# Order of the Pool engine's work in the output-projection stage: tag setup, clearing of the first expert row buffers and zeroing of the odd accumulator

A Trainium2 kernel in raw Bass, reviewed for correctness before it was run.

## The reference

~~~python
import math
import jax, jax.numpy as jnp
from jax import lax
import numpy as np
D_MODEL = 1024
BATCH = 1
SEQ = 512
DEPTH = 1
CHUNK = 64
PLE_DIM = 256
SG_BLOCK = 128
SG_GROUPS = 4
SG_WIDTH = 512
SG_GROUP_CH = SG_WIDTH // SG_GROUPS
SB_HEADS = 8
SB_HEAD_DIM = 64
SB_WIDTH = SB_HEADS * SB_HEAD_DIM
SB_QBLOCK = 128
IN_SIZES = (SG_WIDTH, SG_WIDTH, SB_WIDTH, SB_WIDTH, SB_WIDTH, D_MODEL, D_MODEL)
IN_PROJ_WIDTH = 2 * SG_WIDTH + 3 * SB_WIDTH + 2 * D_MODEL
IN_SPLITS = (SG_WIDTH, 2 * SG_WIDTH, 2 * SG_WIDTH + SB_WIDTH, 2 * SG_WIDTH + 2 * SB_WIDTH,
             2 * SG_WIDTH + 3 * SB_WIDTH, 2 * SG_WIDTH + 3 * SB_WIDTH + D_MODEL)
N_EXPERTS = 64
N_GROUPS = 8
TOPK_GROUPS = 4
TOP_K = 8
EXPERT_FF = 256
SHARED_FF = 256
ROUTED_SCALE = 2.5
MOE_BLOCK = 128
LN_EPS = 1e-5
DEEPNORM_ALPHA = (2.0 * DEPTH) ** 0.25
DEEPNORM_BETA = (8.0 * DEPTH) ** -0.25
kernel_name = "hybrid_sgmlp_stickbreak_moe_deepnorm"
def layer_norm(x, g, b):
    xf = x.astype(jnp.float32)
    mu = jnp.mean(xf, axis=-1, keepdims=True)
    xc = xf - mu
    var = jnp.mean(jnp.square(xc), axis=-1, keepdims=True)
    y = xc * lax.rsqrt(var + LN_EPS)
    return (y * g.astype(jnp.float32) + b.astype(jnp.float32)).astype(x.dtype)
def spatial_gating(u, v, ln_g, ln_b, w_s, b_s):
    bsz, seq, _ = u.shape
    nb = seq // SG_BLOCK
    v = layer_norm(v, ln_g, ln_b).reshape(bsz, nb, SG_BLOCK, SG_GROUPS, SG_GROUP_CH)
    pos = jnp.arange(SG_BLOCK)
    mask = (pos[None, :] // CHUNK) <= (pos[:, None] // CHUNK)
    w = jnp.where(mask[None], w_s, jnp.zeros_like(w_s))
    s = jnp.einsum('gij,bnjgc->bnigc', w, v) + b_s.T[None, None, :, :, None]
    return u * s.reshape(bsz, seq, SG_WIDTH)
def stick_breaking_attention(q, k, v):
    bsz, seq, _, _ = q.shape
    q = q.transpose(0, 2, 1, 3)
    k = k.transpose(0, 2, 1, 3)
    v = v.transpose(0, 2, 1, 3)
    scale = 1.0 / math.sqrt(SB_HEAD_DIM)
    outs = []
    for blk in range(seq // SB_QBLOCK):
        lo = blk * SB_QBLOCK
        hi = lo + SB_QBLOCK
        z = jnp.einsum('bhqd,bhkd->bhqk', q[:, :, lo:hi], k[:, :, :hi]).astype(jnp.float32) * scale
        t_idx = lo + jnp.arange(SB_QBLOCK)[:, None]
        s_idx = jnp.arange(hi)[None, :]
        causal = s_idx < t_idx
        log_1m = jnp.where(causal, jax.nn.log_sigmoid(-z), 0.0)
        tail = lax.cumsum(log_1m, axis=3, reverse=True) - log_1m
        a = jnp.where(causal, jnp.exp(jax.nn.log_sigmoid(z) + tail), 0.0)
        outs.append(jnp.einsum('bhqk,bhkd->bhqd', a.astype(v.dtype), v[:, :, :hi]))
    o = jnp.concatenate(outs, axis=2)
    return o.transpose(0, 2, 1, 3).reshape(bsz, seq, SB_WIDTH)
def moe_ffn(x, router_w, router_bias, w_gate, w_up, w_down, sh_gate, sh_up, sh_down):
    bsz, seq, dm = x.shape
    n_tok = bsz * seq
    xf = x.reshape(n_tok, dm)
    scores = jax.nn.sigmoid((xf @ router_w).astype(jnp.float32))
    sel = scores + router_bias.astype(jnp.float32)
    grp = jnp.sum(lax.top_k(sel.reshape(n_tok, N_GROUPS, N_EXPERTS // N_GROUPS), 2)[0], axis=-1)
    _, gidx = lax.top_k(grp, TOPK_GROUPS)
    gmask = jnp.any(gidx[:, :, None] == jnp.arange(N_GROUPS)[None, None, :], axis=1)
    emask = jnp.repeat(gmask, N_EXPERTS // N_GROUPS, axis=1)
    _, eidx = lax.top_k(jnp.where(emask, sel, -jnp.inf), TOP_K)
    wsel = jnp.take_along_axis(scores, eidx, axis=1)
    wsel = wsel / jnp.sum(wsel, axis=-1, keepdims=True) * ROUTED_SCALE
    n_assign = n_tok * TOP_K
    flat_e = eidx.reshape(n_assign).astype(jnp.int32)
    flat_tok = jnp.repeat(jnp.arange(n_tok, dtype=jnp.int32), TOP_K)
    flat_w = wsel.reshape(n_assign)
    order = jnp.argsort(flat_e)
    sorted_e = flat_e[order]
    counts = jnp.bincount(flat_e, length=N_EXPERTS).astype(jnp.int32)
    starts = jnp.cumsum(counts) - counts
    padded = (counts + MOE_BLOCK - 1) // MOE_BLOCK * MOE_BLOCK
    pad_ends = jnp.cumsum(padded)
    pad_starts = pad_ends - padded
    dest = pad_starts[sorted_e] + jnp.arange(n_assign, dtype=jnp.int32) - starts[sorted_e]
    n_blocks = n_assign // MOE_BLOCK + N_EXPERTS
    n_rows = n_blocks * MOE_BLOCK
    row_tok = jnp.full((n_rows,), n_tok, jnp.int32).at[dest].set(flat_tok[order])
    row_w = jnp.zeros((n_rows,), jnp.float32).at[dest].set(flat_w[order])
    block_e = jnp.minimum(jnp.searchsorted(pad_ends, jnp.arange(n_blocks, dtype=jnp.int32) * MOE_BLOCK,
                                           side='right'), N_EXPERTS - 1)
    x_pad = jnp.concatenate([xf, jnp.zeros((1, dm), xf.dtype)], axis=0)
    def expert_block(args):
        tok, e = args
        xb = x_pad[tok]
        hb = jax.nn.silu(xb @ w_gate[e]) * (xb @ w_up[e])
        return hb @ w_down[e]
    yb = lax.map(expert_block, (row_tok.reshape(n_blocks, MOE_BLOCK), block_e))
    yb = yb.reshape(n_rows, dm) * row_w[:, None].astype(yb.dtype)
    routed = jax.ops.segment_sum(yb, row_tok, num_segments=n_tok + 1)[:n_tok]
    shared = (jax.nn.silu(xf @ sh_gate) * (xf @ sh_up)) @ sh_down
    return (routed + shared).reshape(bsz, seq, dm)
def setup_inputs(seed: int = 0) -> dict:
    key = jax.random.key(seed)
    ks = jax.random.split(key, 26)
    L = DEPTH
    D = D_MODEL
    def nrm(k, shape, scale):
        return jax.random.normal(k, shape, jnp.float32) * scale
    return {
        "x": nrm(ks[0], (BATCH, SEQ, D), 1.0),
        "p": nrm(ks[1], (DEPTH, BATCH, SEQ, PLE_DIM), 1.0),
        "ln_in_g": 1.0 + nrm(ks[2], (D,), 0.02),
        "ln_in_b": nrm(ks[3], (D,), 0.02),
        "w_in": nrm(ks[4], (L, D, IN_PROJ_WIDTH), D ** -0.5),
        "sg_ln_g": 1.0 + nrm(ks[5], (L, SG_WIDTH), 0.02),
        "sg_ln_b": nrm(ks[6], (L, SG_WIDTH), 0.02),
        "sg_w_s": nrm(ks[7], (L, SG_GROUPS, SG_BLOCK, SG_BLOCK), SG_BLOCK ** -0.5),
        "sg_b_s": 1.0 + nrm(ks[8], (L, SG_GROUPS, SG_BLOCK), 0.1),
        "w_branch_a": nrm(ks[9], (L, SG_WIDTH, D), SG_WIDTH ** -0.5),
        "w_branch_b": nrm(ks[10], (L, SB_WIDTH, D), SB_WIDTH ** -0.5),
        "w_out": nrm(ks[11], (L, D, D), D ** -0.5 * DEEPNORM_BETA),
        "ln1_g": 1.0 + nrm(ks[12], (L, D), 0.02),
        "ln1_b": nrm(ks[13], (L, D), 0.02),
        "router_w": nrm(ks[14], (L, D, N_EXPERTS), D ** -0.5),
        "router_bias": nrm(ks[15], (L, N_EXPERTS), 0.01),
        "moe_w_gate": nrm(ks[16], (L, N_EXPERTS, D, EXPERT_FF), D ** -0.5),
        "moe_w_up": nrm(ks[17], (L, N_EXPERTS, D, EXPERT_FF), D ** -0.5),
        "moe_w_down": nrm(ks[18], (L, N_EXPERTS, EXPERT_FF, D), EXPERT_FF ** -0.5 * DEEPNORM_BETA),
        "sh_w_gate": nrm(ks[19], (L, D, SHARED_FF), D ** -0.5),
        "sh_w_up": nrm(ks[20], (L, D, SHARED_FF), D ** -0.5),
        "sh_w_down": nrm(ks[21], (L, SHARED_FF, D), SHARED_FF ** -0.5 * DEEPNORM_BETA),
        "ple_w_proj": nrm(ks[22], (L, PLE_DIM, D), PLE_DIM ** -0.5 * DEEPNORM_BETA),
        "ple_w_gate": nrm(ks[23], (L, D, D), D ** -0.5),
        "ln2_g": 1.0 + nrm(ks[24], (L, D), 0.02),
        "ln2_b": nrm(ks[25], (L, D), 0.02),
    }
def reference(x, p, ln_in_g, ln_in_b, w_in, sg_ln_g, sg_ln_b, sg_w_s, sg_b_s, w_branch_a, w_branch_b,
              w_out, ln1_g, ln1_b, router_w, router_bias, moe_w_gate, moe_w_up, moe_w_down,
              sh_w_gate, sh_w_up, sh_w_down, ple_w_proj, ple_w_gate, ln2_g, ln2_b):
    bsz, seq, _ = x.shape
    h = layer_norm(x, ln_in_g, ln_in_b)
    for i in range(DEPTH):
        proj = h @ w_in[i]
        u, v_sg, q, k, v_sb, g_a, g_b = jnp.split(proj, IN_SPLITS, axis=-1)
        y_a = spatial_gating(jax.nn.gelu(u), jax.nn.gelu(v_sg), sg_ln_g[i], sg_ln_b[i], sg_w_s[i], sg_b_s[i])
        y_b = stick_breaking_attention(q.reshape(bsz, seq, SB_HEADS, SB_HEAD_DIM),
                                       k.reshape(bsz, seq, SB_HEADS, SB_HEAD_DIM),
                                       v_sb.reshape(bsz, seq, SB_HEADS, SB_HEAD_DIM))
        merged = jax.nn.sigmoid(g_a) * (y_a @ w_branch_a[i]) + jax.nn.sigmoid(g_b) * (y_b @ w_branch_b[i])
        h = layer_norm(DEEPNORM_ALPHA * h + merged @ w_out[i], ln1_g[i], ln1_b[i])
        r = DEEPNORM_ALPHA * h + moe_ffn(h, router_w[i], router_bias[i], moe_w_gate[i], moe_w_up[i],
                                         moe_w_down[i], sh_w_gate[i], sh_w_up[i], sh_w_down[i])
        r = r + jax.nn.sigmoid(r @ ple_w_gate[i]) * (p[i] @ ple_w_proj[i])
        h = layer_norm(r, ln2_g[i], ln2_b[i])
    return h
_drawn_inputs = setup_inputs
def setup_inputs(seed=0):
    import zlib
    import numpy as np
    out = dict(_drawn_inputs(seed))
    spreads = {}
    factors = {'sg_ln_g': 3.49, 'sg_ln_b': 3.434, 'ln2_g': 2.854, 'ln2_b': 2.807}
    for name, (base, spread) in spreads.items():
        noise = np.random.default_rng([zlib.crc32(name.encode()), seed]).standard_normal(out[name].shape)
        drawn = base * np.exp(spread * noise) if base else spread * noise
        out[name] = __import__('jax').numpy.asarray(drawn.astype(out[name].dtype))
    for name, factor in factors.items():
        out[name] = (out[name] * factor).astype(out[name].dtype)
    return out
~~~

## The kernel before

This version failed with a data race:

~~~text
RaceCondition: Single-core race (core 0)
WRITE(xg0_133) without proper synchronization with prior op READ(merged_lo_63) which is PE instruction #1501, but this WRITE is only synchronized with PE instructions through #1486.
Prior Instruction I-2540 :  PE Matmult out=[dt.float32@ps_set+3584:[[4096, 128], [1, 512]]] in=[dt.float32r@w_hi_50_set+6144:[[8192, 128], [1, 512]], dt.float32r@merged_lo_63_set+2304:[[4096, 128], [1, 128]]] start_tensor_calc=False stop_tensor_calc=False tile_size=(128, 128) tile_position=(0, 0) 
Current Instruction I-9762 :  PL Memset out=[dt.float32@xg0_133_set:[[1024, 128], [1, 1024]]] mode=Const constant=0  update:S[moe_cleared]++1
~~~

Parts that the change does not touch are left out, as marked.

~~~python
from contextlib import ExitStack
from dataclasses import dataclass
import concourse.bass as bass
from concourse import mybir
P = 128
D = 1024
SEQ = 512
NT = SEQ // P
KD = D // P
SG = 512
SGG = 4
HEADS = 8
HD = 64
NE = 64
NGRP = 8
FF = 256
PLE = 256
LN_EPS = 1e-5
ALPHA = 2.0 ** 0.25
ROUTED_SCALE = 2.5
SLOTS = 128
FAR = 4096.0
HC = 2048
NSPLIT = 4
NRAW = 2
DENSE_PIECES = 26
# ... lines 27 to 31 left out
ALU = mybir.AluOpType
ACT = mybir.ActivationFunctionType
AX = mybir.AxisListType.X
KB = 1024
# ... lines 36 to 169 left out
class NormSemaphores:
    def __init__(self, nc, ctx):
        def sem(name):
            return ctx.enter_context(nc.semaphore(f"norm_{name}"))
# ... lines 174 to 181 left out
class RowNorm:
    SPREAD = 5
# ... lines 184 to 307 left out
class WeightRing:
    def __init__(self, nc, m, ctx, tag, pieces, raw):
        self.nc, self.m, self.pieces, self.raw = nc, m, pieces, raw
        self.slots = len(raw)
        self.loaded = [ctx.enter_context(nc.semaphore(f"{tag}_loaded{i}")) for i in range(self.slots)]
        self.hi_split = ctx.enter_context(nc.semaphore(f"{tag}_hi_split"))
        self.lo_split = ctx.enter_context(nc.semaphore(f"{tag}_lo_split"))
        self.half_loaded, self.half_hi, self.half_lo = (ctx.enter_context(nc.semaphore(f"{tag}_half_{kind}"))
# ... lines 316 to 377 left out
class FirstExperts:
    def __init__(self, nc, m, ctx, a, acc_odd_dram):
        def sem(name):
            return ctx.enter_context(nc.semaphore(f"moe_{name}"))
# ... lines 382 to 389 left out
    def load_gate_up(self, sp, x):
        self.load_half(sp, x, 0)
        self.load_half(sp, x, 1)
    def clear(self, pool, q):
        self.nc.gpsimd.memset(self.m.xg[q][:], 0.0).then_inc(self.cleared, 1)
    def store_zeros(self, pool):
        pool.wait_ge(self.cleared, 1)
        for t in range(NT):
            self.nc.gpsimd.dma_start(self.acc_odd[t * P:(t + 1) * P, :], self.m.xg[0][:]).then_inc(self.put[1], 16)
class MergedParts:
    def __init__(self, nc, m, ctx):
        self.nc, self.m = nc, m
        self.hi_done, self.lo_done, self.rows_in = (
            ctx.enter_context(nc.semaphore(f"merged_{n}")) for n in ("hi_done", "lo_done", "rows_in"))
# ... lines 404 to 411 left out
def mix_stage(nc, m, ps, stack, norm_semaphores, a, h0, ring, merged_parts, CAP):
    MAIN, SIDE, Z, TURN, YB = (0, 1), 2, (3, 4), (5, 6), 7
    SGT = 3
    FIRST_UNITS = (0, 1, 2, 7)
    NPAIRS = NT * HEADS // 2
    def sem(name):
        return stack.enter_context(nc.semaphore(f"mix_{name}"))
# ... lines 419 to 436 left out
    SPLIT_AFTER_PAIR = {6: (14,), 7: (15,), 8: (16,), 14: (17,), 15: (18, 19)}
    SPLIT_AFTER_GATE = {10: (20,), 11: (21,), 12: (22,), 14: (23,)}
# ... lines 439 to 764 left out
        norm.low_part(dve, 0)
        ring.split_lo_half(dve, 1)
        rows_statistics(1)
        norm.finish_on_vector(dve, 1)
        ring.split_lo(dve, 1)
        norm.low_part(dve, 1)
        rows_statistics(2)
        norm.finish_on_vector(dve, 2)
        rows_statistics(3)
        norm.low_part(dve, 2)
        norm.finish_on_vector(dve, 3)
        norm.low_part(dve, 3)
        for i in range(2, 6):
            ring.split_lo(dve, i)
        dve.wait_ge(sg_turned, 1)
        chained(nc.vector.tensor_copy(m.sg_wT[:], ps[:, SGT].rearrange("p (g n) -> p g n", n=P)))
        nc.vector.memset(m.sg_wT[HD:P, :, 0:HD], 0.0).then_inc(sg_w_ready, 1)
        for t in range(NT):
            v = m.v[:, t]
            dve.wait_ge(gelu_out, t + 1)
            chained(nc.vector.bn_stats(m.stats[:, t, 0], v))
            nc.vector.bn_aggr(m.mv[:, t], m.stats[:, t, 0:1]).then_inc(v_moments, 1)
            if t >= 2:
                ring.split_lo(dve, 4 + t)
        for t in range(NT):
            dve.wait_ge(v_rooted, t + 1)
            scale_and_shift(nc, m, chained, t).then_inc(v_stats, 1)
        for t in range(NT):
            v = m.v[:, t]
            dve.wait_ge(v_scaled, t + 1)
            chained(nc.vector.tensor_tensor(v, v, m.sg_g[:], ALU.mult))
            nc.vector.tensor_tensor(v, v, m.sg_bb[:], ALU.add).then_inc(v_normed, 1)
        def copy_out(u, dst):
            dve.wait_ge(projected, u + 1)
            nc.vector.tensor_copy(dst, ps[:, MAIN[u % 2]]).then_inc(copied, 1)
        def gate_u(t):
            dve.wait_ge(gelu_out, 8)
            dve.wait_ge(gated, t + 1)
            mixed, y = m.gate[:, t % 2], m.uT[:, :, t * P:(t + 1) * P]
            chained(nc.vector.tensor_tensor(mixed, ps[:, Z[t % 2]], m.sg_b[:], ALU.add))
            nc.vector.tensor_tensor(y, y, mixed.rearrange("p (g i) -> p g i", i=P), ALU.mult).then_inc(ya_ready, 1)
        def low_ya(t):
            dve.wait_ge(ya_hi, t + 1)
            nc.vector.tensor_tensor(m.yaT_lo[:, :, t * P:(t + 1) * P], m.uT[:, :, t * P:(t + 1) * P],
                                    m.yaT_hi[:, :, t * P:(t + 1) * P].bitcast(F32),
                                    ALU.subtract).then_inc(ya_lo, 1)
        for f in range(4):
            copy_out(8 + f, m.qT[:, f])
        gate_u(0)
        gate_u(1)
        ring.split_lo(dve, 8)
        copy_out(12, m.kT[:, 0])
        gate_u(2)
        ring.split_lo(dve, 9)
        copy_out(13, m.kT[:, 1])
        gate_u(3)
        copy_out(14, m.kT[:, 2])
        low_ya(0)
        low_ya(1)
        ring.split_lo(dve, 10)
        copy_out(15, m.kT[:, 3])
        low_ya(2)
        low_ya(3)
        ring.split_lo(dve, 11)
        for t in range(NT):
            copy_out(16 + t, m.vsb[:, t])
        ring.split_lo(dve, 12)
        ring.split_lo(dve, 13)
        for b in range(2):
            last = nc.vector.memset(m.stick[:, b, P:SEQ + 1:P], 1.0)
        chained(last)
        def merge(g):
            j, f = divmod(g, 4)
            rows = m.merged[:, 4 * (j % 2) + f]
            dve.wait_ge(gate_ready, g + 1)
            dve.wait_ge(branch_sum, g + 1)
            gate = m.gate[:, g % 2]
            if j < 2:
                nc.vector.tensor_tensor(rows, gate, ps[:, SIDE], ALU.mult).then_inc(merged, 1)
            else:
                chained(nc.vector.tensor_tensor(gate, gate, ps[:, SIDE], ALU.mult))
                nc.vector.tensor_tensor(rows, rows, gate, ALU.add).then_inc(merged, 1)
        def low_yb(qb):
            dve.wait_ge(yb_hi, qb + 1)
            nc.vector.tensor_tensor(m.ybT_lo[:, :, qb * P:(qb + 1) * P], turned_view(YB),
                                    m.ybT_hi[:, :, qb * P:(qb + 1) * P].bitcast(F32),
                                    ALU.subtract).then_inc(yb_lo, 1)
        for p in range(NPAIRS + 1):
            if block_done(p) is not None:
                low_yb(block_done(p))
            if p < NPAIRS:
                for s in (2 * p, 2 * p + 1):
                    n = width(s)
                    b = s % 2
                    dve.wait_ge(sig_ready, s + 1)
                    chained(nc.vector.tensor_tensor_scan(m.stick[:, b, 0:n][:, ::-1], m.sig_neg[:, b, 0:n][:, ::-1],
                                                         m.sig_neg[:, b, 0:n][:, ::-1], 1.0, ALU.mult, ALU.bypass))
                    nc.vector.tensor_tensor(m.sig_pos[s % 4][:, 0:n], m.sig_pos[s % 4][:, 0:n],
                                            m.stick[:, b, 1:n + 1], ALU.mult).then_inc(a_ready, 1)
            if p % 2 == 0 and p >= 2:
                merge(p // 2 - 1)
            for i in SPLIT_AFTER_PAIR.get(p, ()):
                ring.split_lo(dve, i)
        low_yb(NT - 1)
        for g in range(8, 16):
            merge(g)
            merged_parts.low_part(dve, g - 8)
            for i in SPLIT_AFTER_GATE.get(g, ()):
                ring.split_lo(dve, i)
        ring.split_lo(dve, 24)
    return Stage(sync, tensor, scalar, vector, gpsimd)
def out_stage(nc, m, ps, stack, norm_semaphores, a, h0, h1, ring, merged_parts, routing, early):
    MAIN = (7, 2)
    FIRST = DENSE_PIECES - 4
    def sem(name):
        return stack.enter_context(nc.semaphore(f"out_{name}"))
    summed, added = sem("summed"), sem("added")
    for half in range(2):
        ring.freed[FIRST + half], ring.freed[FIRST + 2 + half] = (summed, 2 * NT - 1), (summed, 2 * NT)
    norm = RowNorm(nc, m, ps, norm_semaphores, banks=(0,))
    routing.rows_stored = (norm_semaphores.rows_out, 16 * (norm.before + NT))
    routing.row_norm, routing.products_done = norm, (summed, 2 * NT)
    def sync(sp):
        routing.load_router(sp)
        sp.wait_ge(*ring.freed[FIRST - 1])
        norm.load_affine(sp, a["ln1_g"][0], a["ln1_b"][0])
        early.load_half(sp, Expert(0, 0, 0), 0)
        ring.load(sp, FIRST + 4)
        ring.load(sp, FIRST + 5)
        for t in range(NT):
            if t == NT - 1:
                sp.wait_ge(summed, 2 * NT)
                early.load_half(sp, Expert(0, 0, 0), 1)
                sp.wait_ge(ring.lo_split, FIRST + 6)
                routing.load_down(sp)
            norm.store(sp, t, h1)
        early.load_gate_up(sp, Expert(0, 0, 1))
    def tensor(pe):
        for u in range(2 * NT):
            t, c = divmod(u, 2)
            if u >= 2:
                pe.wait_ge(added, u - 1)
            for kk in range(KD):
                i = FIRST + 2 * c + kk // 4
                if t == 0 and kk % 4 == 0:
                    ring.ready(pe, i)
                if u == 0:
                    pe.wait_ge(merged_parts.lo_done, kk + 1)
                last = product3(nc, ps[:, MAIN[u % 2]], m.merged_hi[:, kk, t * P:(t + 1) * P],
                                m.merged_lo[:, kk, t * P:(t + 1) * P], ring.hi(i)[:, kk % 4],
                                ring.lo(i)[:, kk % 4], kk == 0, kk == KD - 1)
            last.then_inc(summed, 1)
            if c == 1 and t >= 1:
                norm.turn(pe, t - 1)
        pe.wait_ge(norm_semaphores.lo_done, norm.before + 2)
        routing.gate_up(pe, 0)
        norm.turn(pe, NT - 1)
        routing.gate_up(pe, 1, 0, 4)
        pe.wait_ge(norm_semaphores.lo_done, norm.before + NT)
    def scalar(act):
        ring.split_hi(act, FIRST + 3)
        for t in range(NT):
            if t == NT - 1:
                routing.split_router_high(act)
                ring.split_hi(act, FIRST + 4)
                ring.split_hi(act, FIRST + 5)
            if t >= 1:
                norm.high_part(act, t - 1)
            norm.deviate(act, t)
            if t < NT - 1:
                norm.centre(act, t)
    def vector(dve):
        ring.split_lo(dve, FIRST + 3)
        dve.wait_ge(merged_parts.rows_in, 16 * NT)
        for t in range(NT):
            for c in range(2):
                u = 2 * t + c
                if u == 2 * NT - 2:
                    routing.split_router_low(dve)
                if u == 2 * NT - 1:
                    ring.split_lo(dve, FIRST + 4)
                    ring.split_lo(dve, FIRST + 5)
                dve.wait_ge(summed, u + 1)
                row = m.x[:, t, c * 512:(c + 1) * 512]
                last = nc.vector.scalar_tensor_tensor(out=row, in0=row, scalar=ALPHA, in1=ps[:, MAIN[u % 2]],
                                                      op0=ALU.mult, op1=ALU.add).then_inc(added, 1)
                dve.wait_ge(added, u + 1)
                norm.half_statistics(dve, t, c)
            if t == NT - 1:
                norm.finish_on_vector(dve, t)
            else:
                norm.finish(dve, t)
            if t >= 1:
                norm.low_part(dve, t - 1)
            if t < NT - 1:
                norm.gain(dve, t)
    def gpsimd(pool):
        for t in range(NT - 1):
            norm.shift(pool, t)
            if t == 1:
                early.clear(pool, 0)
                early.store_zeros(pool)
                early.clear(pool, 1)
                routing.set_tags(pool)
    return Stage(sync, tensor, scalar, vector, gpsimd)
class Routing:
    LOGIT, SCORE, MAIN, POS = 0, 3, (5, 6, 1, 2), 7
    TURN, SUM = (4, 0), (5, 1, 5, 5)
    ADDED = (0, 0, 1, 3)
    ALL = slice(NT * NE, (NT + 1) * NE)
    GU_PIECE = DENSE_PIECES
    def __init__(self, nc, m, ps, ctx, a, ring, acc_dram, acc_odd_dram):
        def sem(name):
            return ctx.enter_context(nc.semaphore(f"route_{name}"))
        self.nc, self.m, self.ps, self.a, self.ring = nc, m, ps, a, ring
        self.acc, self.acc_odd = acc_dram, acc_odd_dram
        self.router_in, self.down_in = sem("router_in"), sem("down_in")
        self.router_hi, self.router_split, self.logits, self.logits_out, self.logits_turned, self.scored = (
            sem("router_hi"), sem("router_split"), sem("logits"), sem("logits_out"), sem("logits_turned"), sem("scored"))
        self.picked, self.counted, self.peak_ready = sem("picked"), sem("counted"), sem("peak_ready")
        self.weighed = sem("weighed")
        self.gu_sum, self.silu_out, self.h_ready = sem("gu_sum"), sem("silu_out"), sem("h_ready")
        self.turned, self.hT_ready, self.summed, self.acc_ready = (sem("turned"), sem("hT_ready"), sem("summed"),
                                                                   sem("acc_ready"))
        self.chain, self.index_base, self.rows_out = sem("chain"), sem("index_base"), sem("rows_out")
        self.links = 0
    def load_router(self, sp):
        m, a = self.m, self.a
        sp.dma_start(m.router[:], a["router_w"][0].rearrange("(p k) n -> p k n", p=P)).then_inc(self.router_in, 16)
        sp.dma_start(m.r_bias[:], a["router_bias"][0].partition_broadcast(P)).then_inc(self.router_in, 16)
    def load_down(self, sp):
        sp.dma_start(self.m.sh_down[:], self.a["sh_w_down"][0].rearrange("(p j) n -> p (j n)", p=P)) \
          .then_inc(self.down_in, 16)
    def set_tags(self, pool):
        nc, m = self.nc, self.m
        for t in range(NT):
            nc.gpsimd.memset(m.tags[:, t, :, 0:1], float(t * P))
            nc.gpsimd.iota(m.tags[:, t, :, 1:2], pattern=[[0, NE], [0, 1]], base=0, channel_multiplier=1,
                           allow_small_or_imprecise_dtypes=True)
            last = nc.gpsimd.memset(m.tags[:, t, :, 2:3], -FAR)
        last.then_inc(self.index_base, 1)
    def score(self, pe):
        nc, m, ps = self.nc, self.m, self.ps
        pe.wait_ge(self.router_split, 1)
        for k in range(KD):
            last = product3(nc, ps[0:NE, self.LOGIT], m.r_hi[:, k], m.r_lo[:, k], m.act_hi[:, k], m.act_lo[:, k],
                            k == 0, k == KD - 1)
        last.then_inc(self.logits, 1)
    def turn_scores(self, pe):
        nc, m, ps = self.nc, self.m, self.ps
        pe.wait_ge(self.logits_out, 1)
        for t in range(NT):
            last = nc.tensor.transpose(ps[:, self.SCORE, t * NE:(t + 1) * NE], m.logit[0:NE, t * P:(t + 1) * P],
                                       m.ident[0:NE, 0:NE])
        last.then_inc(self.logits_turned, 1)
    def gate_up(self, pe, t, begin=0, end=KD):
        nc, m, ps, ring = self.nc, self.m, self.ps, self.ring
        for kk in range(begin, end):
            i = self.GU_PIECE + kk // 4
            if t == 0 and kk % 4 == 0:
                ring.ready(pe, i)
            last = product3(nc, ps[:, self.MAIN[t]], m.act_hi[:, kk, t * P:(t + 1) * P],
                            m.act_lo[:, kk, t * P:(t + 1) * P], ring.hi(i)[:, kk % 4],
                            ring.lo(i)[:, kk % 4], kk == 0, kk == KD - 1)
        if end == KD:
            last.then_inc(self.gu_sum, 1)
    def count(self, pe):
        nc, m, ps = self.nc, self.m, self.ps
        pe.wait_ge(self.picked, 1)
        for t in range(NT):
            for o in range(t + 1):
                nc.tensor.matmul(ps[:, self.POS, t * NE:(t + 1) * NE], m.ones_bf[:] if o < t else m.earlier_bf[:],
                                 m.pick_bf[:, o], start=(o == 0), stop=(o == t))
        for o in range(NT):
            last = nc.tensor.matmul(ps[:, self.POS, self.ALL], m.ones_bf[:], m.pick_bf[:, o],
                                    start=(o == 0), stop=(o == NT - 1))
        last.then_inc(self.counted, 1)
    def turn_h(self, pe, t):
        nc, m, ps = self.nc, self.m, self.ps
        pe.wait_ge(self.h_ready, t + 1)
        if t >= 2:
            pe.wait_ge(self.hT_ready, t - 1)
        elif self.TURN[t] == self.LOGIT:
            pe.wait_ge(self.logits_out, 1)
        for j in range(2):
            last = nc.tensor.transpose(ps[:, self.TURN[t % 2], j * P:(j + 1) * P], m.sh_h[:, t, j::2], m.ident[:])
        last.then_inc(self.turned, 1)
    def down(self, pe, t):
        nc, m, ps = self.nc, self.m, self.ps
        if t == 0:
            pe.wait_ge(self.down_in, 16)
        pe.wait_ge(self.hT_ready, t + 1)
        if t >= 2:
            pe.wait_ge(self.acc_ready, self.ADDED[t])
        else:
            pe.wait_ge(self.h_ready, 2 * t + 2)
        for c in range(2):
            for j in range(2):
                last = nc.tensor.matmul(ps[:, self.SUM[t] + c], m.sh_hT[:, j, t * P:(t + 1) * P],
                                        m.sh_down[:, j * D + c * 512:j * D + (c + 1) * 512],
                                        start=(j == 0), stop=(j == 1))
        last.then_inc(self.summed, 1)
    def store_rows(self, act, t):
        act.wait_ge(self.acc_ready, t + 1)
        if t == 2:
            act.wait_ge(self.rows_out, 16 * 2)
        act.dma_start(self.acc[t * P:(t + 1) * P, :], self.m.x[:, t]).then_inc(self.rows_out, 16)
    def split_router_high(self, act):
        act.wait_ge(self.router_in, 32)
        self.nc.scalar.activation(self.m.r_hi[:], self.m.router[:], ACT.Copy).then_inc(self.router_hi, 1)
    def sigmoid(self, act):
        act.wait_ge(self.logits_turned, 1)
        self.nc.scalar.activation(self.m.score[:],
                                  self.ps[:, self.SCORE, 0:NT * NE].rearrange("p (t e) -> p t e", e=NE),
                                  ACT.Sigmoid).then_inc(self.scored, 1)
    def silu(self, act, t):
        act.wait_ge(self.gu_sum, t + 1)
        self.nc.scalar.activation(self.m.sh_h[:, t], self.ps[:, self.MAIN[t], 0:FF],
                                  ACT.Silu).then_inc(self.silu_out, 1)
    def copy_hT(self, act, t):
        act.wait_ge(self.turned, t + 1)
        self.nc.scalar.activation(self.m.sh_hT[:, :, t * P:(t + 1) * P],
                                  self.ps[:, self.TURN[t % 2], 0:2 * P].rearrange("p (j n) -> p j n", n=P),
                                  ACT.Copy).then_inc(self.hT_ready, 1)
    def chained(self, dve, ins):
        self.links += 1
        ins.then_inc(self.chain, 1)
        dve.wait_ge(self.chain, self.links)
    def split_router_low(self, dve):
        m = self.m
        dve.wait_ge(self.router_hi, 1)
        self.nc.vector.tensor_tensor(m.r_lo[:], m.router[:], m.r_hi[:].bitcast(F32),
                                     ALU.subtract).then_inc(self.router_split, 1)
    def copy_logits(self, dve):
        nc, m = self.nc, self.m
        dve.wait_ge(self.logits, 1)
        nc.vector.tensor_copy(m.logit[0:NE, :], self.ps[0:NE, self.LOGIT]).then_inc(self.logits_out, 1)
    def pick(self, dve):
        nc, m = self.nc, self.m
        def chained(ins):
            self.chained(dve, ins)
        dve.wait_ge(self.scored, 1)
        chained(nc.vector.tensor_tensor(m.sel[:], m.score[:], m.r_bias[:].unsqueeze(1).to_broadcast([P, NT, NE]),
                                        ALU.add))
        for t in range(NT):
            for q in range(NGRP):
                last = nc.vector.max(out=m.top[:, t, q], in_=m.sel[:, t, q * 8:(q + 1) * 8])
        chained(last)
        chained(nc.vector.tensor_tensor(m.grp[:], m.top[:, :, :, 0], m.top[:, :, :, 1], ALU.add))
        for t in range(NT):
            mine = m.grp[:, t].unsqueeze(2).to_broadcast([P, NGRP, NGRP])
            other = m.grp[:, t].unsqueeze(1).to_broadcast([P, NGRP, NGRP])
            nc.vector.tensor_tensor(m.beats[:, t], other, mine, ALU.is_gt)
            last = nc.vector.tensor_tensor(m.ties[:, t], other, mine, ALU.is_equal)
        chained(last)
        for t in range(NT):
            last = nc.vector.tensor_tensor(m.ties[:, t], m.ties[:, t], m.lower_grp[:], ALU.mult)
        chained(last)
        chained(nc.vector.tensor_tensor(m.beats[:], m.beats[:], m.ties[:], ALU.add))
        chained(nc.vector.tensor_reduce(m.rank[:].rearrange("p t g -> p (t g)"),
                                        m.beats[:].rearrange("p t g o -> p (t g) o"), AX, ALU.add))
        chained(nc.vector.tensor_scalar(m.rank[:], m.rank[:], 3.5, -1e30, ALU.is_gt, ALU.mult))
        chained(nc.vector.tensor_tensor(m.sel[:].rearrange("p t (g e) -> p (t g) e", e=8),
                                        m.sel[:].rearrange("p t (g e) -> p (t g) e", e=8),
                                        m.rank[:].rearrange("p t g -> p (t g)").unsqueeze(2)
                                        .to_broadcast([P, NT * NGRP, 8]), ALU.add))
        for t in range(NT):
            last = nc.vector.max(out=m.top8[:, t], in_=m.sel[:, t])
        chained(last)
        for t in range(NT):
            last = nc.vector.match_replace(out=m.rest[:, t], in_to_replace=m.top8[:, t], in_values=m.sel[:, t],
                                           imm_value=-3e38)
        chained(last)
        chained(nc.vector.tensor_scalar(m.rest[:], m.rest[:], -2e38, None, ALU.is_lt))
        nc.vector.tensor_copy(m.pick_bf[:], m.rest[:]).then_inc(self.picked, 1)
    def weigh(self, dve):
        nc, m = self.nc, self.m
        def chained(ins):
            self.chained(dve, ins)
        chained(nc.vector.tensor_tensor(m.score[:], m.score[:], m.rest[:], ALU.mult))
        chained(nc.vector.tensor_reduce(m.den[:], m.score[:], AX, ALU.add))
        chained(nc.vector.reciprocal(m.den[:], m.den[:]))
        for t in range(NT):
            last = nc.vector.tensor_scalar(m.score[:, t], m.score[:, t], m.den[:, t:t + 1], ROUTED_SCALE,
                                           ALU.mult, ALU.mult)
        chained(last)
        dve.wait_ge(self.index_base, 1)
        for part in range(3):
            tag = m.tags[:, :, :, 3 + part]
            chained(nc.vector.tensor_copy(tag, m.score[:]))
            if part < 2:
                chained(nc.vector.tensor_tensor(m.score[:], m.score[:], tag, ALU.subtract))
        dve.sem_inc(self.weighed, 1)
    def place(self, dve):
        nc, m, ps = self.nc, self.m, self.ps
        self.chained(dve, nc.vector.tensor_scalar(m.sel[:], m.rest[:], -FAR, FAR, ALU.mult, ALU.add))
        dve.wait_ge(self.counted, 1)
        nc.vector.tensor_tensor(m.slot_of[:], m.sel[:],
                                ps[:, self.POS, 0:NT * NE].rearrange("p (t e) -> p t e", e=NE), ALU.add)
        self.chained(dve, nc.vector.tensor_reduce(m.peak[:], ps[:, self.POS, self.ALL], AX, ALU.max))
        nc.vector.tensor_copy(m.peak_i[:], m.peak[:]).then_inc(self.peak_ready, 1)
        dve.wait_ge(self.peak_ready, 1)
    def times_up(self, dve, t):
        dve.wait_ge(self.silu_out, t + 1)
        self.nc.vector.tensor_tensor(self.m.sh_h[:, t], self.m.sh_h[:, t], self.ps[:, self.MAIN[t], FF:2 * FF],
                                     ALU.mult).then_inc(self.h_ready, 1)
    def add_rows(self, dve, t):
        m, b = self.m, self.SUM[t]
        dve.wait_ge(self.summed, t + 1)
        rows = m.x[:, t].rearrange("p (c n) -> p c n", n=512)
        self.nc.vector.scalar_tensor_tensor(out=rows, in0=rows, scalar=ALPHA, in1=self.ps[:, b:b + 2],
                                            op0=ALU.mult, op1=ALU.add).then_inc(self.acc_ready, 1)
def experts_stage(nc, m, ps, stack, a, h1, acc_dram, acc_odd_dram, CAP, early, routing, embedding):
    GU, HT, XT, Y, TAGS = (0, 1), 2, 3, 5, 7
    ROW_COLS, WEIGHT_COLS = 384, 416
    LEAD = 2
    LEAD4 = 4
    ROUNDS = -(-SEQ // CAP)
    QUADS = NE // 4
    ZEROS = (0, NT)
    w_down = a["moe_w_down"][0]
    def sem(name):
        return stack.enter_context(nc.semaphore(f"moe_{name}"))
    gu_in, put, cleared = early.gu_in, early.put, early.cleared
    dn_in = [sem(f"dn_in{b}") for b in range(2)]
    dn_end = [sem(f"dn_end{b}") for b in range(2)]
# ... lines 1191 to 1227 left out
    def sync(sp):
        def load_gate_up(x):
            for half in range(2):
                sp.wait_ge(gu_lo, 2 * x.it + half - 4 + 1 + 2 * LEAD)
                early.load_half(sp, x, half)
        def load_down(x, at):
            if at in (-2, -1):
# ... lines 1235 to 1614 left out
    def gpsimd(pool):
# ... lines 1616 to 1652 left out
        pool.wait_ge(*routing.rows_stored)
        early.clear(pool, 2)
        early.clear(pool, 3)
        for q in range(4):
            gather(Expert(0, 0, q))
        rounds(pool, body, embedding.gpsimd)
    return Stage(sync, tensor, scalar, vector, gpsimd, prime)
class Embedding:
    MAIN, TURN, PT = (0, 1), (3, 5), (7, 0)
    def __init__(self, nc, m, ps, ctx, norm_semaphores, a, acc_dram, acc_odd_dram, out):
        def sem(name):
            return ctx.enter_context(nc.semaphore(f"ple_{name}"))
# ... lines 1665 to 1672 left out
        self.row_sum, self.turned, self.hi_done, self.lo_done = (sem("row_sum"), sem("turned"), sem("hi_done"),
                                                                 sem("lo_done"))
        self.summed, self.gate_ready, self.gate_used, self.added = (sem("summed"), sem("gate_ready"),
                                                                    sem("gate_used"), sem("added"))
    def begin(self):
# ... lines 1678 to 1719 left out
    def tensor(self, pe):
# ... lines 1721 to 1743 left out
        for u in range(2 * NT):
# ... lines 1745 to 1749 left out
            if u == 0:
# ... lines 1751 to 1760 left out
                for kk in range(KD):
                    last = nc.tensor.matmul(ps[:, MAIN[0]], m.act_lo[:, kk, 0:P], ring.hi(kk // 4)[:, kk % 4],
                                            start=False, stop=(kk == KD - 1))
                last.then_inc(self.summed, 1)
                turn(1)
                continue
            if c == 0:
                pe.wait_ge(self.lo_done, t + 1)
            for kk in range(KD):
# ... lines 1770 to 1772 left out
                last = product3(nc, ps[:, MAIN[c]], m.act_hi[:, kk, t * P:(t + 1) * P],
                                m.act_lo[:, kk, t * P:(t + 1) * P], ring.hi(i)[:, kk % 4],
                                ring.lo(i)[:, kk % 4], kk == 0, kk == KD - 1)
            last.then_inc(self.summed, 1)
            if c == 0 and t + 1 < NT:
                turn(t + 1)
    def scalar(self, act):
# ... lines 1780 to 1802 left out
        for t in range(NT):
            for u in (2 * t, 2 * t + 1):
                act.wait_ge(self.summed, u + 1)
                if u >= 2:
                    act.wait_ge(self.added, u - 1)
# ... lines 1808 to 1858 left out
def encoder_block(nc, a, out, CAP=SLOTS):
    h0 = nc.dram_tensor("h0_rows", [SEQ, D], F32, kind="Internal").ap()
    h1 = nc.dram_tensor("h1_rows", [SEQ, D], F32, kind="Internal").ap()
    acc_dram = nc.dram_tensor("residual_rows", [SEQ, D], F32, kind="Internal").ap()
    acc_odd_dram = nc.dram_tensor("odd_rows", [SEQ, D], F32, kind="Internal").ap()
    m = Memory(nc, (nc.sbuf_base + 31) // 32 * 32, CAP)
    with ExitStack() as ctx:
        ps = ctx.enter_context(nc.psum_tensor("ps", [P, 8, 512], F32))
        norm = NormSemaphores(nc, ctx)
        ring = WeightRing(nc, m, ctx, "dense", dense_pieces(a), [m.raw[:, i] for i in range(NRAW)])
        merged_parts = MergedParts(nc, m, ctx)
        early = FirstExperts(nc, m, ctx, a, acc_odd_dram)
        routing = Routing(nc, m, ps, ctx, a, ring, acc_dram, acc_odd_dram)
        embedding = Embedding(nc, m, ps, ctx, norm, a, acc_dram, acc_odd_dram, out[0])
        mix = mix_stage(nc, m, ps, ctx, norm, a, h0, ring, merged_parts, CAP)
        out_rows = out_stage(nc, m, ps, ctx, norm, a, h0, h1, ring, merged_parts, routing, early)
        experts = experts_stage(nc, m, ps, ctx, a, h1, acc_dram, acc_odd_dram, CAP, early, routing, embedding)
        block = ctx.enter_context(nc.Block())
        @block.sync
# ... lines 1878 to 1902 left out
_INS = ["x", "p", "ln_in_g", "ln_in_b", "w_in", "sg_ln_g", "sg_ln_b", "sg_w_s", "sg_b_s", "w_branch_a", "w_branch_b",
        "w_out", "ln1_g", "ln1_b", "router_w", "router_bias", "moe_w_gate", "moe_w_up", "moe_w_down", "sh_w_gate",
        "sh_w_up", "sh_w_down", "ple_w_proj", "ple_w_gate", "ln2_g", "ln2_b"]
def kernel(**inputs):
# ... lines 1907 to 1912 left out
    for name in _INS:
        v = _np.ascontiguousarray(inputs[name])
        arrays[f"in_{name}"] = v
        args[name] = nc.dram_tensor(f"in_{name}", v.shape, _mybir.dt.from_np(v.dtype), kind="ExternalInput").ap()
    out = nc.dram_tensor("out_h", [1, SEQ, D], F32, kind="ExternalOutput").ap()
# ... lines 1918 to 1921 left out
~~~

## The change

The first two expert gather buffers share memory with the split rows that the output projection still multiplies. The change leaves the tag setup after the second row shift, then makes Pool wait until all eight output-projection products have finished. Only then does it clear `xg[0]`, store zeros to the odd accumulator from it, and clear `xg[1]`. Pool finishes every row shift first, so the layer norm is not held up.

~~~diff
--- before.py
+++ after.py
@@ -961,12 +961,13 @@
     def gpsimd(pool):
         for t in range(NT - 1):
             norm.shift(pool, t)
             if t == 1:
-                early.clear(pool, 0)
-                early.store_zeros(pool)
-                early.clear(pool, 1)
                 routing.set_tags(pool)
+        pool.wait_ge(summed, 2 * NT)
+        early.clear(pool, 0)
+        early.store_zeros(pool)
+        early.clear(pool, 1)
     return Stage(sync, tensor, scalar, vector, gpsimd)
 class Routing:
     LOGIT, SCORE, MAIN, POS = 0, 3, (5, 6, 1, 2), 7
     TURN, SUM = (4, 0), (5, 1, 5, 5)
~~~

## The check

The check is the build for the chip, then a run in the instruction-level simulator with its race detector on. The run must end, and the outputs must be finite and agree with the reference within bounds. The ways it can end:

A. it passes
B. a data race: two accesses to the same memory (SBUF, PSUM or DRAM) that nothing orders, a PSUM bank conflict among them
C. a semaphore race: a wait that different increments can meet, or an increment or clear that is not ordered with a wait and can change what the wait sees
D. deadlock or hang: instructions wait on each other for ever, whether the build finds the cycle, the simulator stops, or the run times out
E. NaN or inf turns up in an output or on the way
F. wrong values: finite, but they differ from the reference by more than the check allows
G. a read of memory that was never written or still holds another tile's data, or an access out of bounds
H. the build refuses the kernel: no space, an operand or instruction that the hardware rules do not allow, or a check of the builder such as low-precision accumulation
I. the chip stops the program with an error

## The review, before the run

**The reported overlap.** The failing write was the memset of `xg[0]`. It met a PE read of `merged_lo` at offset 2304, which is 4·512 + 256, so kk = 4 and t = 2. The output sits at 3584 = 7·512, bank 7, which is `MAIN[0]`, so the unit is u = 4.

At t == 1 Pool knew PE only up to the work behind `norm.shift(pool, 1)`. Units 4 to 7 still read `merged_hi` and `merged_lo`.

The new line is `pool.wait_ge(summed, 2 * NT)`. PE runs `for u in range(2 * NT)` and ends each unit with `last.then_inc(summed, 1)`, giving eight increments. Only the eighth meets the wait, and it sits on the last matmul of u = 7. Matmuls finish in program order, so every read of the merged parts precedes both clears. The DVE writes of `merged_lo` are ordered too, because PE waited on `merged_parts.lo_done`.

**Deadlock.** The wait stands after all three `norm.shift` calls.
- u = 7 needs `added` at 6, from DVE at u = 5.
- The turn between u = 5 and u = 6 is `norm.turn(pe, 1)`, which can need shift 1 at most. `norm.turn(pe, 2)` comes after the eighth increment, and shift 2 has already been issued.
- Row 3 uses `finish_on_vector` and has no Pool shift.
- `index_base`, which `weigh` waits on, is raised before the new wait.

No cycle appears.

**Semaphore counts.** `cleared` still goes 1, 2 here and 3, 4 in the expert stage. `store_zeros` waits for 1, which only the clear of `xg[0]` can supply, since the clear of `xg[1]` is issued later. `put[1]` still receives 4·16 = 64, matching `ZEROS = (0, NT)`. `summed` gains a waiter but no new increment.

**Clear, then zero store.** The Trainium skill's "GPSIMD Engine Reference" says that consecutive Pool instructions are no barrier across cores. The explicit wait on `cleared` orders the memset before the DMAs. The memset of `xg[1]` touches another buffer while those DMAs read `xg[0]`.

**Zero store, then gather.** The first gather into `xg[0]` must wait for the zero DMAs to finish reading it. That code is not shown, but the order of clear, store and gather and the counts are unchanged.

**`xg[2]` and `xg[3]`.** They follow `pool.wait_ge(*routing.rows_stored)`. SP stores row 3 only after its own `sp.wait_ge(summed, 2 * NT)`, so these clears are also ordered after the merged reads.

**Other late writers over the merged parts.** DVE takes `summed` at 8 before its last add, and ACT's `deviate` for row 3 depends on that row's statistics. SP waits for the same count before half 1 and `load_down`. Later work on these engines is therefore ordered.

What can still write before the eighth product includes the first half load, the affine and router loads, `r_hi`, `r_lo`, the norm's own outputs and `tags`. SP issues its loads at the start of the stage, so they probably ran before the reported race without a complaint.

**Least trusted place.** `routing.set_tags(pool)` stays at t == 1 with the old, weak ordering. The previous run stopped before reaching it. Tags run to at least index 5 per expert, so about 4·64·6·2 = 3072 bytes per partition. If that region lies over either merged part, the same race returns under another name. The memory map is not shown. The edit separates tags from the clears, which suggests that they do not share the region. Everything later than the old stop is untested as well.

**Build, values, uninitialised reads.** `summed` is in scope in `out_stage`. Shapes, dtypes and arithmetic are unchanged. Both buffers are still cleared, and the odd accumulator is still zeroed by the same four stores. No PSUM access is added.

Chances: A 0.63, B 0.26, C 0.02, D 0.03, E 0.01, F 0.03, G 0.01, H 0.01, I 0.00.

Forecast: A

## The result

The version passed the check. It also gave the right result on a Trainium2 chip.

## Why

**The reported pair.** The failing run named a read of `merged_lo` at offset 2304 into bank 7. Since 2304 = 4·512 + 256, the read is kk = 4, t = 2. Offset 3584 = 7·512 is bank 7, which is `MAIN[0]`, so the unit is u = 4. In the earlier version Pool issued `early.clear(pool, 0)` right after `norm.shift(pool, 1)`, and by the tool's text it was ordered with PE only through #1486. The read was #1501.

**What orders it now.** `pool.wait_ge(summed, 2 * NT)` asks for 8. PE runs u = 0 to 7 and raises `summed` once per unit, by `last.then_inc(summed, 1)` on the unit's last matmul. The eighth increment comes from u = 7. Matmuls finish in program order (the Trainium skill, "TensorE: Matmul & The Clock Gate"), so every merged read is done before the first clear.

**Why 8 and not 7.** The memset covers 1024 consecutive words per partition, and `merged_lo` holds 512 words per kk. If the two tensors line up word for word, any such run that overlaps 2304 to 2431 also holds t = 3 columns: 2432 to 2559, or else 1920 to 2047. Units 6 and 7 read those columns. A wait for `2 * NT - 1` would leave u = 7 unordered (not run). Moving the clears behind shift 2 without the wait is not shown to suffice either. No printed line ties that shift to u = 6 or u = 7 (not run).

**Why the wait does not hang.** It stands after the whole shift loop. PE's u = 7 needs `added` at 6, which DVE raises at u = 5. The only row turn between u = 5 and u = 6 is `norm.turn(pe, 1)`, and shift 1 has already been issued. `norm.turn(pe, 2)` follows the eighth increment.

One slip here would be to place the wait between shift 0 and shift 1. PE would then reach `norm.turn(pe, 1)`, ahead of u = 6 and u = 7. Pool would stand at the wait, ahead of shift 1. If that turn needs row 1's shift, Pool would wait for the eighth increment and PE for the shift, and neither could move (not run; the body of `turn` is left out).

**Clear, store, gather.** `store_zeros` still opens with `pool.wait_ge(self.cleared, 1)`, and only the clear of `xg[0]` precedes it. The DMAs therefore read finished zeros. `put[1]` still gains 4·16 = 64. No count changed, so waits written against `cleared` and `put` keep their meaning.

**Tags.** `routing.set_tags(pool)` kept its early place and weaker ordering. `index_base` is raised before the new wait, so the new wait does not delay that increment for `weigh`. The passing run, with the race detector on, reported no conflict there.

**What is not settled.** The memory map is left out. Whether `xg[1]` also lies over the merged parts is not shown, because the earlier run stopped at `xg[0]`. Whether the tags are safe because they lie elsewhere or because of an ordering in lines left out is open. No run separates the new wait from the move past shift 2.

## On a chip

A simulator pass leaves open whether the Pool cores and DMAs overlap differently in time on silicon; here one chip run also gave the right result, and that alone does not prove the ordering. The ordering rests on the code's waits: on `summed` for the merged reads, and on `cleared` between the memset and the zero stores. That the second is needed rests on the Trainium skill, "GPSIMD Engine Reference", by which one Pool instruction does not hold back the next across the cores.

## The review in hindsight

The forecast was right. The deciding step was reading the tool's offsets back to u = 4 and then counting `summed` to eight: "Only the eighth meets the wait, and it sits on the last matmul of u = 7." The deadlock check then placed `norm.turn(pe, 1)` and `norm.turn(pe, 2)` against that increment.

The review stopped short in one place. It said that units 4 to 7 read the merged parts, but did not show that u = 7 reads words under `xg[0]`. The printed shapes, 1024 words against 512 per kk, show this if the two line up word for word, and so show that no smaller count would do.

The 0.26 on a race came mostly from `set_tags`, whose region cannot be placed from the printed lines. The run closed that doubt, not the argument. The remark that SP's early loads "probably ran before the reported race without a complaint" was also an inference; the pass agrees with it.

## What to carry to other kernels

When a buffer is cleared early over memory that another engine still reads, wait on a count that only the last reader, or work ordered after it, can supply, and work that count out from the loop. Check too that the earlier readers have finished by then: matmuls finish in program order, but DMAs need not. Then check that nothing the last reader needs, directly or through another engine, stands behind the new wait on the waiting engine. Use the offsets and shapes in the race report to find which trip read the bytes and which later trips read them too. Work that stays at the old place keeps the old ordering and needs its own check.
